# A change to a kernel

A Trainium2 kernel in raw Bass. Each change is traced through the code before it is run; then its result is given, and at the end why.

## The inputs

From the reference program:

~~~python
D_MODEL = 1024
BATCH = 1
SEQ = 256
DEPTH = 1
ATTN_HEADS = 8
ATTN_KV_GROUPS = 2
HEAD_DIM = 64
IDX_HEADS = 4
IDX_DIM = 64
TOPK_MAX = 256
Q_BLOCK = 128
NUM_BUCKETS = 32
MAX_DISTANCE = 128
HGRN_HEADS = 4
HGRN_DIM = 128
HGRN_CHUNK = 64
CONV_W = 512
CONV_K = 3
D_FF = 4 * D_MODEL
ATTN_W = ATTN_HEADS * HEAD_DIM
KV_W = ATTN_KV_GROUPS * HEAD_DIM
HGRN_W = HGRN_HEADS * HGRN_DIM
N_BRANCH = 3
EPS = 1e-6
SPLITS = (ATTN_W, KV_W, KV_W,
          IDX_HEADS * IDX_DIM, IDX_DIM, IDX_HEADS,
          HGRN_W, HGRN_W, HGRN_W, HGRN_W,
          CONV_W, CONV_W, CONV_W,
          N_BRANCH * D_MODEL)
D_IN_PROJ = sum(SPLITS)
DEPTH_2 = 2
CHUNK = 64
QBLOCK = 128
H_FOX = 8
H_CHK = 8
N_LEFT_CHUNKS = 8
BAND = (N_LEFT_CHUNKS + 1) * CHUNK
REL_CLIP = 256
N_REL = CHUNK - 1 + REL_CLIP + 1
FORGET_BIAS = 3.0
H_SB = 8
H_MLA = 8
Q_LORA = 384
KV_LORA = 256
NOPE_DIM = 64
ROPE_DIM = 32
V_DIM = 64
ROPE_THETA = 10000.0
D_FF_2 = 4 * D_MODEL
N_EVEN = (DEPTH_2 + 1) // 2
def setup_inputs(seed=0):
    out = dict(first_inputs(seed))
    for name, value in second_inputs(seed + 1).items():
        if name != "x":
            out[name + "_2"] = value
    return out
def setup_inputs(seed=0):
    import zlib
    import numpy as np
    out = dict(_drawn_inputs(seed))
    spreads = {}
    factors = {'q_norm_g': 8.0,
     'k_norm_g': 8.0,
     'hgrn_norm_g': 8.0,
     'ln_mlp_g': 3.003,
     'norm_mix_2': 2.672,
     'rel_bias_2': 4.986,
     'q_norm_2': 8.0,
     'kv_norm_2': 7.033}
    for name, (base, spread) in spreads.items():
        noise = np.random.default_rng([zlib.crc32(name.encode()), seed]).standard_normal(out[name].shape)
        drawn = base * np.exp(spread * noise) if base else spread * noise
        out[name] = __import__('jax').numpy.asarray(drawn.astype(out[name].dtype))
    for name, factor in factors.items():
        out[name] = (out[name] * factor).astype(out[name].dtype)
    return out
~~~

## The kernel

This version passes the check below. Parts that the changes do not touch are left out, as marked.

~~~python
from contextlib import ExitStack
import concourse.bass as bass
import numpy as np
from concourse import mybir
F32 = mybir.dt.float32
F32R = mybir.dt.float32r
I32 = mybir.dt.int32
ALU = mybir.AluOpType
ACT = mybir.ActivationFunctionType
AX = mybir.AxisListType
P = 128
S = 256
TT = S // P
D = 1024
KT = D // P
UNIT = 1024
RAW = 4
RING = 8
LEAD = 6
EPS = 1e-6
NEG = -1e30
TAKEN = -3e38
FF = 4096
GROUP = 512
PAIRS = (FF // GROUP - 2) // 2
NG = FF // GROUP
HALVES = 2 * NG
HB = 32
# ... lines 29 to 45 left out
    for name, kind, cols in (("aq", "T", 512), ("akv", "T", 260), ("iqk", "F", 384), ("hf", "F", 512),
                             ("hq", "F", 512), ("hi", "T", 512), ("cc", "F", 512), ("ch", "F", 512),
                             ("cb", "F", 512), ("hg", "T", 512)):
# ... lines 49 to 54 left out
    for name, kind, cols in (("fa", "F", 128), ("fq", "F", 512), ("fk", "F", 512), ("fv", "T", 512),
                             ("bv", "T", 512), ("bq", "F", 512), ("bk", "F", 512)):
# ... lines 57 to 61 left out
    for name, kind, cols, nkt in (("sq", "F", 512, KT), ("sk", "F", 512, KT), ("cq", "T", 384, KT),
                                  ("ckv", "T", 288, KT), ("sv", "T", 512, KT), ("uq0", "T", 512, 3),
                                  ("uq1", "T", 256, 3), ("kn", "T", 512, 2), ("vn", "T", 512, 2)):
# ... lines 65 to 77 left out
G_Q, G_K, G_CONV, G_CQ, G_CKV, G_H, G_BF = 48, 49, 50, 62, 65, 67, 68
# ... lines 79 to 81 left out
for _ in range(4):
# ... lines 83 to 89 left out
ARENA = 20744
def model(nc, stream, const, small, pos, relb, rb2, gfin, x_in, scratch, decay, out):
    with ExitStack() as ctx:
# ... lines 93 to 95 left out
        def sem(name):
            if name not in sems:
                sems[name] = ctx.enter_context(nc.semaphore(name))
            return sems[name]
# ... lines 100 to 110 left out
        stat = sb("stat", [P, 256])
        posi = sb("posi", [P, TT], I32)
        arena = sb("arena", [P, ARENA])
        ps = ctx.enter_context(nc.psum_tensor("ps", [P, 8, 512], F32))
        W0, W1, W2, W3 = 4, 5, 6, 7
# ... lines 116 to 125 left out
        def cs(col, n=P):
# ... lines 127 to 169 left out
        gbc = arena[:, 5120:6144]
# ... lines 171 to 198 left out
        qTm = c3(arena[:, 0:2048], a=8)
# ... lines 200 to 205 left out
        junk = qTd.rearrange("p a b -> p (a b)")[:, 0:512]
        kTm = c3(arena[:, 2048:4096], a=8)
        ss = stat[:, 240:244]
        posf = stat[:, 0:2]
        rs = stat[:, 2:4]
        nt = stat[:, 4:6]
        st20 = stat[:, 8:28]
        rs20 = stat[:, 28:48]
        nt20 = stat[:, 48:68]
        mx = stat[:, 68:84]
        nmx = stat[:, 84:100]
        sums = stat[:, 100:116]
        rsum = stat[:, 116:132]
        top8 = stat[:, 132:140]
        wi = stat[:, 140:148].rearrange("p (a b) -> p a b", a=TT)
        g8 = stat[:, 148:149]
        cnq = stat[:, 150:166]
        hdT = stat[:, 200:232]
        bias1 = stat[:, 255:256]
# ... lines 225 to 238 left out
        for n in JOBS:
            pair_of[n] = c % 2
            c += {"M": HALVES, "O": 2}.get(JOBS[n]["kind"], 1)
        la_at = [[(W2 + k // 2, (k % 2) * S) for k in range(3)], [(W2, k * S) for k in range(2)]]
        latent = [[y[:, 1, 0:3, :] for y in Y], [h[:, 0:2, :] for h in hT]]
        G_LAT = (G_CQ, G_CKV)
# ... lines 245 to 262 left out
        steps_ab[29, 0] = [(2, 9)]
        steps_cd = {(24 + n // 2, n % 2): [(3, n)] for n in range(8)}
        steps_cd[24, 0] = [(3, -1), (3, 0)]
        steps_cd[28, 0] = [(3, 8)]
        steps_cd[29, 0] = [(3, 9)]
# ... lines 268 to 273 stand in the diff
            for t in range(TT):
                sp.dma_start(x[:, t, :], x_in[t * P:(t + 1) * P, :]).then_inc(sem(f"x_in{t}"), 16)
            sp.dma_start(cst[:, 0:P], const[:, 0:P]).then_inc(sem("id_in"), 16)
            sp.dma_start(sml[:], small).then_inc(sem("id_in"), 16)
            def load(slot, u):
                sp.dma_start(raw[:, slot, :], stream[u, :, :]).then_inc(sem(f"ld{slot}"), 16)
            def loads(first, last):
                for u in range(first, min(last, -(-first // RAW) * RAW)):
                    sp.wait_ge(sem("lo_done"), u - RAW + 1)
                    load(u % RAW, u)
                first = min(last, -(-first // RAW) * RAW)
                whole = (last - first) // RAW
                if whole:
                    with sp.Fori(0, whole) as r:
                        for slot in range(RAW):
                            sp.wait_ge(sem("lo_done"), r * RAW + (first + slot - RAW + 1))
                            load(slot, r * RAW + (first + slot))
                for u in range(first + whole * RAW, last):
                    sp.wait_ge(sem("lo_done"), u - RAW + 1)
# ... lines 293 to 295 left out
            sp.dma_start(cst[:, P:N_CONST], const[:, P:N_CONST]).then_inc(sem("c_in"), 16)
            sp.dma_start(stat[0:32, 232:240], relb).then_inc(sem("relb_in"), 16)
            sp.dma_start(posi[:], pos).then_inc(sem("p_in"), 16)
# ... lines 299 to 301 left out
            sp.dma_start(Hank2, bass.AP(rb2.tensor, 0, [[1, P], [400, 8], [1, S]])).then_inc(sem("hank"), 16)
            fox = JOBS["fa"]["u0"] // RAW * RAW
            loads(mid_mlp0, fox + 16)
            sp.wait_ge(sem("fx_sum"), 1)
            sp.dma_start(decay, fsum).then_inc(sem("fx_out"), 16)
            loads(fox + 16, fox + 18)
            sp.wait_ge(sem("fx_out"), 16)
            sp.dma_start(bm[:, :, P:3 * P], bass.AP(decay.tensor, 0, [[0, P], [S, 8], [1, S]])).then_inc(sem("fx_all"), 16)
            loads(fox + 18, mid_mlp2)
            sp.dma_start(gbc, bass.AP(gfin.tensor, 0, [[0, P], [1, D]])).then_inc(sem("g_in"), 16)
            loads(mid_mlp2, UNITS)
            for t in range(TT):
# ... lines 314 to 320 stand in the diff
            def three(o, a, b, start, stop):
                pe.matmul(o, a[0], b[0], start=start, stop=False)
                pe.matmul(o, a[0], b[1], start=False, stop=False)
                return pe.matmul(o, a[1], b[0], start=False, stop=stop)
            def wsl(u, a, b):
                return whi[:, u % RING, a:b], wlo[:, u % RING, a:b]
            order = [n for n in JOBS]
            pairs = []
            for n in order:
# ... lines 330 to 336 left out
                elif k == "M":
                    pairs += [((n, h), ("m_sum", HALVES * int(n[3:]) + h + 1)) for h in range(HALVES)]
                else:
                    pairs += [((n, 0), None), ((n, 1), None)]
            idx = {n: i for i, (n, _) in enumerate(pairs)}
# ... lines 342 to 346 left out
            def unit(name, k, X, mid=None):
                j = JOBS[name]
                u = j["u0"] + k
                if k == 0:
                    j["bank"] = pair_free(name)
                pe.wait_ge(sem("lo_done"), u + 1)
                b = j["bank"]
                if j["kind"] == "F":
                    o = ps[:, b + k // 2, (k % 2) * S:(k % 2 + 1) * S]
                    for kt in range(KT):
                        if mid is not None and kt == KT // 2:
                            mid()
                        m = three(o, wsl(u, kt * P, (kt + 1) * P), X(kt), kt == 0, kt == KT - 1)
                else:
                    w = j["cols"]
                    kts = range(k * j["kpu"], min((k + 1) * j["kpu"], j["nkt"]))
                    for t in range(TT):
                        for kt in kts:
                            c = (kt - kts[0]) * w
                            m = three(ps[:, b + t, 0:w], X(kt, t), wsl(u, c, c + w), kt == 0, kt == j["nkt"] - 1)
# ... lines 367 to 371 left out
            def first_two(i, jobs):
                outs = []
                for no, (name, k) in enumerate(jobs):
                    j = JOBS[name]
                    if k == 0:
                        j["bank"] = pair_free(name)
                    outs.append((j["u0"] + k, ps[:, j["bank"] + k // 2, (k % 2) * S:(k % 2 + 1) * S], k == 0))
                for kts in (range(0, KT // 2), range(KT // 2, KT)):
                    for no, (u, o, opens) in enumerate(outs):
                        if kts.start == 0 and no == 1:
                            turn_x(2 * i, 1)
                        pe.wait_ge(sem("lo_done"), u + 1)
                        for kt in kts:
                            if no == 0 and kt % 2 == 0:
                                pe.wait_ge(sem("n_lo"), 8 * i + kt // 2 + 1)
                            a, b = wsl(u, kt * P, (kt + 1) * P), h_all(kt)
                            pe.matmul(o, a[0], b[0], start=opens and kt == 0, stop=kt == KT - 1, skip_group_check=True)
                            pe.matmul(o, a[0], b[1], start=False, stop=kt == KT - 1, skip_group_check=True)
                            m = pe.matmul(o, a[1], b[0], start=False, stop=kt == KT - 1, skip_group_check=True)
# ... lines 391 to 395 left out
            def y_of(slot):
                def f(kt, t):
                    c = slice(t * P, (t + 1) * P)
                    return Y[0][:, slot, kt, c], Y[1][:, slot, kt, c]
                return f
# ... lines 401 to 428 left out
            x_n = arena[:, 0:2048].rearrange("p (a b) -> p a b", a=TT)
# ... lines 430 to 583 left out
            def mlp(i):
                base = JOBS[f"mlp{i}"]["u0"]
                def up_first(u):
                    b = pair_free((f"mlp{i}", 0))
                    for kts in (range(0, KT // 2), range(KT // 2, KT)):
                        for k in range(2):
# ... lines 590 to 597 left out
                            pe.wait_ge(sem("lo_done"), u + k + 1)
# ... lines 599 to 603 left out
                def up(g, u, r=0):
                    if g == 0:
                        up_first(u)
                    for k in range(2 if g == 0 else 0, 4):
# ... lines 608 to 611 left out
                        elif k % 2 == 0:
                            pe.wait_ge(sem("m_sum"), r * 4 + (HALVES * i + half - 1))
# ... lines 614 to 618 left out
                        pe.wait_ge(sem("lo_done"), r * 16 + (u + k + 1))
# ... lines 620 to 623 left out
                def down(g, u, r=0):
                    for k in range(4):
                        if k < 2:
                            pe.wait_ge(sem("m_lo"), r * 4 + (HALVES * i + 2 * g + k + 1))
                        pe.wait_ge(sem("lo_done"), r * 16 + (u + k + 1))
                        half = k // 2
                        for t in range(TT):
                            for q in range(2):
                                kt = 2 * (k % 2) + q
                                m = three(ps[:, W0 + TT * half + t, :], y_of(g % 2)(kt, t),
                                          wsl(u + k, q * 512, (q + 1) * 512),
                                          g == 0 and kt == 0, g == NG - 1 and kt == 3)
                            if g == NG - 1 and k % 2 and t == 0:
                                m.then_inc(sem("acc"), 1)
# ... lines 638 to 643 stand in the diff
                with pe.Fori(0, PAIRS) as r:
# ... lines 645 to 651 stand in the diff
                kh, half, q = k // 4, (k // 2) % 2, k % 2
                if t == 0:
                    if k in (0, 2):
                        j[half] = pair_free((name, half))
                    pe.wait_ge(sem("lo_done"), u + 1)
                for kk in range(2):
                    kt = 2 * q + kk
                    m = three(ps[:, j[half] + t, :], y_of(kh)(kt, t), wsl(u, kk * 512, (kk + 1) * 512),
# ... lines 660 to 664 left out
            def out_job(name, i, a, plan, first):
                for k in range(4):
                    out_part(name, k, 0)
                    steps(plan, first + k, 0)
                    out_part(name, k, 1)
                    steps(plan, first + k, 1)
                pe.wait_ge(sem("y_lo"), Y_DONE[a] + 1)
                for k in (4, 5, 6):
                    out_part(name, k, 0)
                    steps(plan, first + k, 0)
# ... lines 675 to 680 left out
            def spread_rs(i):
                pe.wait_ge(sem("n_rs"), i)
                pe.wait_ge(sem("n_lo"), 8 * i + 4)
                for t in range(TT):
                    m = pe.matmul(ps[:, W3, t * P:(t + 1) * P], rs[:, t:t + 1].to_broadcast([P, P]), cs(C_ID),
# ... lines 686 to 707 left out
            for u, (name, k) in enumerate(seq):
# ... lines 709 to 715 left out
                if u == 5:
                    pe.wait_ge(sem("fx_sum"), 1)
                    for t in range(TT):
                        m = tr(ps[:, W0, 8 * t:8 * t + 8], fsum[:, t * P:(t + 1) * P], 8)
# ... lines 720 to 743 left out
            def sb_sums(p):
                for j in range(2):
                    pe.wait_ge(sem("sb_nl"), 2 * p + j + 1)
                    for n in (sbn_hi, sbn_lo):
                        pe.matmul(ps[:, W0 + j, 0:3 * P], nsuf_r, n[:, j, :], start=False, stop=True,
                                  skip_group_check=True)
                for j in range(2):
                    m = pe.matmul(ps[:, W0 + j, P:S], cs(C_NONE), sbn[:, j, S:S + P], start=False, stop=True,
                                  skip_group_check=True)
# ... lines 753 to 817 left out
        def _(act):
            link_no = [0]
            def link(i):
                link_no[0] += 1
                i.then_inc(sem("act_link"), 1)
                act.wait_ge(sem("act_link"), link_no[0])
# ... lines 824 to 830 left out
            def evac(name, dst, func=ACT.Copy, scale=1.0, wait=None, rows=None):
# ... lines 832 to 843 left out
                if rows is not None:
                    act.wait_ge(sem("n_rs"), rows)
                    act.activation(dst[:, 0, :], src[:, 0, :], func, scale=rs[:, 0:1])
                    act.activation(dst[:, 1, :], src[:, 1, :], func, scale=rs[:, 1:2]).then_inc(sem("evac"), 1)
                    return
                act.activation(dst, src, func, scale=scale).then_inc(sem("evac"), 1)
            def hi_x(i, b):
                act.wait_ge(sem("n_tr"), 4 * i + b + 1)
                for k in (2 * b, 2 * b + 1):
                    m = act.activation(hT[0][:, k, :], ps[:, W0 + b, (k % 2) * S:(k % 2 + 1) * S], ACT.Copy,
                                       scale=sml[:, GAIN[i] + k:GAIN[i] + k + 1])
                m.then_inc(sem("n_hi"), 1)
            def squares(i, half):
                for t in range(TT):
                    c = TT * half + t
                    act.wait_ge(sem("x_ok"), 4 * (i - 1) + c + 1)
                    act.activation(junk, x[:, t, half * 512:(half + 1) * 512], ACT.Square,
                                   accum_out=ss[:, c:c + 1]).then_inc(sem("n_ss"), 1)
                    act.wait_ge(sem("n_ss"), TT + 4 * (i - 1) + c + 1)
# ... lines 863 to 867 left out
            def rsqrt(r, v, ready, count, signal):
                act.wait_ge(sem(ready), count)
                link(act.activation(r, v, ACT.Ln))
                act.activation(r, r, ACT.Exp, scale=-0.5).then_inc(sem(signal), 1)
            def att_step(a, n):
                def exps(n):
# ... lines 874 to 879 left out
                    for j in range(2):
                        m = act.activation(Pb[:, n % 2, j * w:(j + 1) * w], Lb[:, n % 2, j * w:(j + 1) * w], ACT.Exp,
                                           bias=nmx[:, c + j:c + j + 1], accum_out=sums[:, c + j:c + j + 1])
                    m.then_inc(sem("att_exp"), 1)
                def copy(n):
# ... lines 885 to 889 left out
                    act.activation(PTb[:, n % 2, 0:w], ps[:, W2, 0:w], ACT.Copy).then_inc(sem("att_ptc"), 1)
# ... lines 891 to 900 left out
            def y_hi(no, slot):
                for b in range(2):
                    act.wait_ge(sem("y_tr"), 2 * no + b + 1)
                    m = act.activation(Y[0][:, slot, 2 * b:2 * b + 2, :], ps[:, W0 + b, :], ACT.Copy,
                                       scale=sml[:, G_H:G_H + 1])
                    m.then_inc(sem("y_hi"), 1)
            act.preload_act_table_set("natural_log_exp_and_others")
            for t in range(TT):
                act.wait_ge(sem(f"x_in{t}"), 16)
                act.activation(arena[:, 2048 + t * 512:2560 + t * 512], x[:, t, 0:512], ACT.Square,
                               accum_out=ss[:, t:t + 1]).then_inc(sem("n_ss"), 1)
                act.wait_ge(sem("n_ss"), t + 1)
                act.wait_ge(sem("n_v"), t + 1)
                link(act.activation(rs[:, t:t + 1], ss[:, t:t + 1], ACT.Ln, bias=nt[:, t:t + 1], scale=1.0 / D))
                act.activation(rs[:, t:t + 1], rs[:, t:t + 1], ACT.Exp, scale=-0.5).then_inc(sem("n_r"), 1)
# ... lines 916 to 931 left out
            def hi_mixed(b):
                act.wait_ge(sem("mx_tr"), b + 1)
                at = mixed_at(2 * b)
                act.activation(Y8[0][:, at:at + 2, :], ps[:, W0 + b, :], ACT.Copy).then_inc(sem("mx_hi"), 1)
            for u in range(JOBS["wo0"]["u0"]):
# ... lines 937 to 944 left out
                if u in ends:
                    evac(ends[u], *L1[ends[u]])
                    if ends[u][0] == "g":
# ... lines 948 to 950 left out
                        act.activation(g, g, ACT.Exp, scale=-1.0).then_inc(sem("g_ok"), 1)
                if u == 3:
                    act.wait_ge(sem("t5_ps"), 1)
                    act.activation(t5_row, ps[0:8, W0, 0:384], ACT.Copy).then_inc(sem("t5_row"), 1)
# ... lines 955 to 961 left out
                if u == 13:
                    act.wait_ge(sem("qk_tr"), 1)
                    act.activation(kTd, ps[:, W0, 0:S], ACT.Copy, scale=sml[:, G_K:G_K + 1])
                    act.activation(qTd, ps[:, W1:W1 + 2, :].rearrange("p a (b c) -> p (a b) c", b=2), ACT.Copy,
                                   scale=g8).then_inc(sem("qk_T"), 1)
# ... lines 967 to 972 left out
                if u == E_FROM + 1:
                    act.wait_ge(sem("hg_e1"), 1)
                    link(act.activation(hE, hE, ACT.Exp))
                    act.activation(hE, hE, ACT.Ln, bias=bias1).then_inc(sem("hg_ln"), 1)
# ... lines 977 to 983 left out
                if u == E_FROM + 9:
                    act.activation(hE, hE, ACT.Exp, scale=-1.0)
                    act.activation(hX, hX, ACT.Exp, scale=-1.0).then_inc(sem("hg_e2"), 1)
                if H_FROM <= u < H_FROM + 12:
# ... lines 988 to 993 left out
                    if stage == 2:
                        act.wait_ge(sem("hg_o"), hd + 1)
                        act.activation(o_all[:, :, hd * P:(hd + 1) * P],
                                       ps[:, W3, 0:S].rearrange("p (a b) -> p a b", a=TT),
                                       ACT.Copy)
                        for t in range(TT):
                            m = act.activation(up_t[:, t, 0:P], ps[:, W3, t * P:(t + 1) * P], ACT.Square,
                                               accum_out=st20[:, 4 * t + hd:4 * t + hd + 1])
                        m.then_inc(sem("hg_oc"), 1)
                if u == H_FROM + 12:
                    link(act.activation(hE, hgt.rearrange("p a b -> p (a b)"), ACT.Exp, scale=-1.0))
                    link(act.activation(hE, hE, ACT.Ln, bias=bias1))
                    act.activation(hE, hE, ACT.Exp, scale=-1.0).then_inc(sem("hg_sg"), 1)
                    rsqrt(rs20[:, 0:8], nt20[:, 0:8], "hg_v", 1, "hg_r")
# ... lines 1008 to 1020 left out
            def mlp(i):
                base = JOBS[f"mlp{i}"]["u0"]
                def up_crossed(half, u, r=0):
                    b = 2 * ((pair_of[f"mlp{i}"] + half) % 2)
                    act.wait_ge(sem("used"), r * 16 + u)
                    if half >= 2:
                        act.wait_ge(sem("m_sum"), r * 4 + (HALVES * i + half - 1))
                    act.activation(crossed[:, half % 2, :, :], ps[:, b:b + 2, S:2 * S],
                                   ACT.Copy).then_inc(sem("m_cross"), 1)
                def up_hi(half, r=0):
                    g, j = divmod(half, 2)
                    act.wait_ge(sem("m_sq"), r * 4 + (HALVES * i + half + 1))
# ... lines 1033 to 1059 left out
                for g in range(2 + 2 * turns, NG):
                    group(g)
                for k in range(NG * 8 - 4, NG * 8 - 1):
                    hi(base + k + LEAD)
                if i < 2:
                    norm(2 * i + 2, 0)
# ... lines 1066 to 1075 stand in the diff
            base = JOBS["fa"]["u0"]
            def steps(plan, u, part):
                for a, n in plan.get((u, part), ()):
                    att_step(a, n)
            for u in range(29):
# ... lines 1081 to 1092 left out
                if u == 2:
                    act.wait_ge(sem("fx_e"), 1)
                    link(act.activation(fe, fe, ACT.Exp))
                    act.activation(fe, fe, ACT.Ln, bias=bias1[0:8]).then_inc(sem("fx_ln"), 1)
# ... lines 1097 to 1109 left out
            def sb_first(p):
                for j in range(2):
                    act.wait_ge(sem("sb_m"), 2 * p + j + 1)
                    act.activation(sbt[:, j, :], sbt[:, j, :], ACT.Exp).then_inc(sem("sb_e"), 1)
                for j in range(2):
                    act.wait_ge(sem("sb_e"), 2 * p + j + 1)
                    act.activation(sbt[:, j, :], sbt[:, j, :], ACT.Ln, bias=bias1).then_inc(sem("sb_l"), 1)
# ... lines 1117 to 1120 left out
            def sb_second(p):
                act.wait_ge(sem("sb_r"), p + 1)
                act.activation(sba[p], ps[:, W0:W0 + 2, 0:3 * P], ACT.Exp).then_inc(sem("sb_a"), 1)
            def sb_hi(c):
                act.wait_ge(sem("sb_v"), c + 1)
                act.activation(Y[0][:, 0, 2 * c:2 * c + 2, :], c3(ps[:, W2 + c, :], a=2), ACT.Copy).then_inc(sem("sb_hi"), 1)
            def la_squares(c):
                src = (cqt, ckt[:, :, 0:256])[c]
                act.wait_ge(sem("evac"), evac_no[("cq", "ckv")[c]] + 1)
                for t in range(TT):
                    n = src.shape[2]
                    at = 768 * c + t * n
                    m = act.activation(kfl.rearrange("p a b -> p (a b)")[:, at:at + n], src[:, t, :], ACT.Square,
                                       accum_out=st20[:, 2 * c + t:2 * c + t + 1])
                m.then_inc(sem("la_ss"), 1)
            def la_hi(c):
                act.wait_ge(sem("la_tr"), c + 1)
                for kt, (b, col) in enumerate(la_at[c]):
                    m = act.activation(latent[c][0][:, kt, :], ps[:, b, col:col + S], ACT.Copy,
                                       scale=sml[:, G_LAT[c] + kt:G_LAT[c] + kt + 1])
                m.then_inc(sem("la_hi"), 1)
            def ml_copy(c):
                dst, scale = (qTm, 96.0 ** -0.5) if c < 2 else (kTm, 1.0)
                act.wait_ge(sem("ml_tr"), c + 1)
                h, b = 4 * (c % 2), W0 + 2 * (c % 2)
                act.activation(dst[0:96, h:h + 4, :], ps[0:96, b:b + 2, :].rearrange("p a (b c) -> p (a b) c", b=2),
                               ACT.Copy, scale=scale).then_inc(sem("ml_T"), 1)
            for u in range(n3):
# ... lines 1149 to 1162 left out
                if u in (13, 17):
                    c = 0 if u == 13 else 1
                    rsqrt(rs20[:, 2 * c:2 * c + 2], nt20[:, 2 * c:2 * c + 2], "la_v", c + 1, "la_r")
# ... lines 1166 to 1186 left out
            for u in range(n3 + 4, n3 + 7):
                steps(steps_cd, u, 0)
                if u == n3 + 6:
                    o_hi(3, 1)
                hi(base + u + LEAD)
# ... lines 1192 to 1197 stand in the diff
            pool.memset(hA, 0.0)
            pool.memset(hMask, 1.0).then_inc(sem("pl_link"), 1)
            pool.wait_ge(sem("pl_link"), 1)
            pool.memset(c3(hMask, a=NHB)[:, :, 0], 0.0).then_inc(sem("pl_c"), 1)
        @block.vector
        def _(dve):
            link_no = [0]
            def link(i):
                link_no[0] += 1
                i.then_inc(sem("dve_link"), 1)
                dve.wait_ge(sem("dve_link"), link_no[0])
            def lo(u, r=0):
# ... lines 1210 to 1212 left out
                dve.tensor_tensor(wlo[:, u % RING, :], raw[:, u % RAW, :], whi[:, u % RING, :].bitcast(F32),
                                  ALU.subtract).then_inc(sem("lo_done"), 1)
# ... lines 1215 to 1223 left out
            tmp2 = stat[:, 6:8]
            qs = stat[:, 244:246]
            x_n = arena[:, 0:2048].rearrange("p (a b) -> p a b", a=TT)
            def lo_x(i, b):
                dve.wait_ge(sem("n_hi"), 4 * i + b + 1)
                for k in (2 * b, 2 * b + 1):
                    m = dve.scalar_tensor_tensor(hT[1][:, k, :], ps[:, W0 + b, (k % 2) * S:(k % 2 + 1) * S],
                                                 sml[:, GAIN[i] + k:GAIN[i] + k + 1],
                                                 hT[0][:, k, :].bitcast(F32), ALU.mult, ALU.subtract)
                m.then_inc(sem("n_lo"), 1)
            def stats(i):
                dve.wait_ge(sem("n_ss"), TT + 4 * i)
# ... lines 1236 to 1242 stand in the diff
                refine(rs, nt, tmp2, "n_rs")
                dve.wait_ge(sem("n_rs"), i // 2)
            def evac_v(name, dst, scale):
                dve.wait_ge(sem("used"), last_unit(name) + 1)
                b = 2 * pair_of[name]
                dve.scalar_tensor_tensor(dst, ps[:, b:b + 2, :].rearrange("p a (b c) -> p (a b) c", b=2), scale,
# ... lines 1249 to 1255 left out
            def keep_rsB(i):
                dve.wait_ge(sem("rsB_ps"), i)
                link(dve.tensor_copy(rsB, ps[:, W3, 0:S]))
            def att_step(a, n, bias):
# ... lines 1260 to 1268 left out
                for j, h in enumerate(heads(a, n)):
                    m = dve.tensor_tensor_reduce(Lb[:, n % 2, j * w:(j + 1) * w], ps[:, W0 + j, 0:w],
                                                 bias(h, t), 1.0, -3e38, ALU.add, ALU.max, mx[:, c + j:c + j + 1])
                link(m)
                dve.tensor_scalar(nmx[:, c:c + 2], mx[:, c:c + 2], -1.0, None, ALU.mult).then_inc(sem("att_nmx"), 1)
            def att_scale(a, n):
# ... lines 1275 to 1278 left out
                link(dve.reciprocal(rsum[:, c:c + 2], sums[:, c:c + 2]))
# ... lines 1280 to 1283 left out
            def o_lo(a, t):
                dve.wait_ge(sem("o_hi"), 2 * a + t + 1)
                c = slice(t * P, (t + 1) * P)
                dve.tensor_tensor(Y[1][:, Y_SLOT[a], :, c], c3(ps[:, W3, :], a=4),
                                  Y[0][:, Y_SLOT[a], :, c].bitcast(F32), ALU.subtract).then_inc(sem("y_lo"), 1)
            def att_slot(a, n, bias):
                att_step(a, n, bias)
# ... lines 1291 to 1294 left out
            def y_lo(no, slot):
                for b in range(2):
                    dve.wait_ge(sem("y_hi"), 2 * no + b + 1)
                    m = dve.scalar_tensor_tensor(Y[1][:, slot, 2 * b:2 * b + 2, :], c3(ps[:, W0 + b, :], a=2),
# ... lines 1299 to 1301 left out
            def half_squares(t):
                dve.wait_ge(sem(f"x_in{t}"), 16)
                link(dve.tensor_tensor_reduce(arena[:, 3072 + t * 512:3584 + t * 512], x[:, t, 512:D], x[:, t, 512:D],
                                              1.0, 0.0, ALU.mult, ALU.add, ss[:, TT + t:TT + t + 1]))
                dve.tensor_scalar(nt[:, t:t + 1], ss[:, TT + t:TT + t + 1], 1.0 / D, EPS, ALU.mult,
                                  ALU.add).then_inc(sem("n_v"), 1)
            def newton(t):
                r, v, q = rs[:, t:t + 1], tmp2[:, t:t + 1], qs[:, t:t + 1]
                dve.wait_ge(sem("n_ss"), t + 1)
                dve.wait_ge(sem("n_v"), t + 1)
                link(dve.scalar_tensor_tensor(v, ss[:, t:t + 1], 1.0 / D, nt[:, t:t + 1], ALU.mult, ALU.add))
                dve.wait_ge(sem("n_r"), t + 1)
# ... lines 1314 to 1378 left out
            for u in range(JOBS["wo0"]["u0"]):
# ... lines 1380 to 1390 left out
                if u == 7:
# ... lines 1392 to 1398 left out
                    dve.tensor_scalar(nt20, st20, 1.0 / 64, EPS, ALU.mult, ALU.add).then_inc(sem("qk_v"), 1)
# ... lines 1400 to 1455 left out
                if u == E_FROM + 6:
                    end = c32[:, :, HB - 1:HB].to_broadcast([P, 32, HB])
                    dve.tensor_tensor(c3(hX, a=32), end, c32, ALU.subtract).then_inc(sem("hg_c"), 1)
# ... lines 1459 to 1491 left out
                if u == H_FROM + 12:
                    dve.wait_ge(sem("hg_oc"), 4)
                    dve.tensor_scalar(nt20[:, 0:8], st20[:, 0:8], 1.0 / P, EPS, ALU.mult, ALU.add).then_inc(sem("hg_v"), 1)
# ... lines 1495 to 1515 left out
            def residual(r, half, bank, last, rows=False):
                for t in range(TT):
                    if t == 0:
                        dve.wait_ge(sem("acc"), 2 * r + half + 1)
                    else:
                        dve.wait_ge(sem("used"), last + 1)
                    v = x[:, t, half * 512:(half + 1) * 512]
                    if rows:
                        m = dve.scalar_tensor_tensor(v, ps[:, bank + t, :], rs[:, t:t + 1], v, ALU.mult, ALU.add)
                    else:
                        m = dve.tensor_tensor(v, v, ps[:, bank + t, :], ALU.add)
                    m.then_inc(sem("x_ok"), 1)
            for u in range(JOBS["wo0"]["u0"], JOBS["mlp0"]["u0"] - 1):
# ... lines 1529 to 1532 left out
                if u == last_unit("wo0"):
                    residual(0, 0, 2 * pair_of["wo0"], u)
# ... lines 1535 to 1537 left out
            residual(0, 1, 2 * pair_of["wo1"], last_unit("wo1"))
# ... lines 1539 to 1541 left out
            stats(1)
            def mlp(i):
                base = JOBS[f"mlp{i}"]["u0"]
                def up_square(half, r=0):
                    b = 2 * ((pair_of[f"mlp{i}"] + half) % 2)
                    v = summed[:, half % 2, :, :]
                    dve.wait_ge(sem("m_cross"), r * 4 + (HALVES * i + half + 1))
                    dve.tensor_tensor(v, ps[:, b:b + 2, 0:S], crossed[:, half % 2, :, :],
                                      ALU.add).then_inc(sem("m_sum"), 1)
                    dve.wait_ge(sem("m_sum"), r * 4 + (HALVES * i + half + 1))
                    dve.scalar_tensor_tensor(sqr[:, half % 2, :, :], v, 0.0, v, ALU.max,
                                             ALU.mult).then_inc(sem("m_sq"), 1)
                def up_lo(half, r=0):
                    g, j = divmod(half, 2)
                    dve.wait_ge(sem("m_hi"), r * 4 + (HALVES * i + half + 1))
                    dve.tensor_tensor(Y[1][:, g % 2, 2 * j:2 * j + 2, :], sqr[:, half % 2, :, :],
                                      Y[0][:, g % 2, 2 * j:2 * j + 2, :].bitcast(F32),
                                      ALU.subtract).then_inc(sem("m_lo"), 1)
# ... lines 1560 to 1577 left out
                turns = PAIRS if i < 2 else PAIRS - 1
                with dve.Fori(0, turns) as r:
                    group(2, r)
                    group(3, r)
                for g in range(2 + 2 * turns, NG):
# ... lines 1583 to 1599 stand in the diff
            chunked = (cs(C_CK), cst[:, C_Z2:C_Z2 + S])
            bias_of = {1: lambda h, t: bm[:, h, 0:P] if t == 0 else bm[:, h, P:3 * P],
                       2: lambda h, t: bm2[:, h, 0:P] if t == 0 else bm2[:, h, P:3 * P],
                       3: lambda h, t: chunked[t]}
            def steps(plan, u, part):
                for a, n in plan.get((u, part), ()):
                    att_slot(a, n, bias_of[a])
            for u in range(29):
# ... lines 1608 to 1636 left out
                if u == 6:
                    dve.wait_ge(sem("fx_cn"), 1)
                    dve.tensor_copy(cnq, ps[:, W0, 0:16]).then_inc(sem("fx_q"), 1)
# ... lines 1640 to 1657 left out
            def close_out(name, r, between=None):
                p0, u0 = 2 * pair_of[name], JOBS[name]["u0"]
                for k in range(4, 7):
# ... lines 1661 to 1663 left out
                    if k == 5:
                        residual(r, 0, p0, u0 + 5)
# ... lines 1666 to 1668 left out
                residual(r, 1, 2 - p0, u0 + 7)
# ... lines 1670 to 1677 left out
            def sb_first(p):
                dve.wait_ge(sem("sb_z"), p + 1)
                for j in range(2):
                    dve.tensor_scalar(sbt[:, j, :], ps[:, W0 + j, 0:3 * P], 30.0, None, ALU.min).then_inc(sem("sb_m"), 1)
            def sb_second(p):
                for j in range(2):
                    dve.wait_ge(sem("sb_l"), 2 * p + j + 1)
                    dve.tensor_tensor(sbn[:, j, :], sbt[:, j, :], ps[:, W0 + j, 0:3 * P], ALU.max).then_inc(sem("sb_n"), 1)
# ... lines 1686 to 1704 left out
            for u in range(n3):
# ... lines 1706 to 1718 left out
                if u in (12, 16):
                    c = 0 if u == 12 else 1
                    dve.wait_ge(sem("la_ss"), c + 1)
                    dve.tensor_scalar(nt20[:, 2 * c:2 * c + 2], st20[:, 2 * c:2 * c + 2], 1.0 / (384, 256)[c], EPS,
# ... lines 1723 to 1786 left out
                steps(steps_cd, u, 1)
            steps(steps_cd, n3 + 4, 0)
            lo(base + n3 + 3 + LEAD)
            steps(steps_cd, n3 + 5, 0)
            close_out("wob", 4, lambda: o_lo(3, 1))
# ... lines 1792 to 1801 stand in the diff
    def put(col, v):
        c[:, col:col + v.shape[1]] = v
    put(C_ID, np.eye(P))
    put(C_FLIP, np.eye(P)[::-1])
    put(C_TRI, i[:, None] <= i[None, :])
# ... lines 1807 to 1821 left out
def units_of(w, kind, kpu):
    k, cols = w.shape
    w = w.reshape(k // P, P, cols)
    if kind == "F":
        return np.ascontiguousarray(w.reshape(k // P, P, cols // P, P).transpose(2, 1, 0, 3)).reshape(cols // P, P, -1)
    n = -(-(k // P) // kpu)
    out = np.zeros((n, P, UNIT), w.dtype)
    for j in range(n):
        part = w[j * kpu:(j + 1) * kpu].transpose(1, 0, 2)
        out[j, :, :part.shape[1] * cols] = part.reshape(P, -1)
    return out
def layout(a):
# ... lines 1834 to 1837 left out
    mats = {
        "aq": np.ascontiguousarray(w[:, 0:512].reshape(D, 2, 4, 64).transpose(0, 2, 1, 3)).reshape(D, 512),
# ... lines 1840 to 1850 left out
    by_group = a["w_up_attn"][0].reshape(2, 4, 64, D).transpose(1, 0, 2, 3)
    ups = (np.ascontiguousarray(by_group).reshape(512, D), a["w_up_hgrn"][0], a["w_up_conv"][0])
# ... lines 1853 to 1857 left out
    parts = []
    for name, j in JOBS.items():
        if j["kind"] in "TF":
            parts.append(units_of(mats[name], j["kind"], j["kpu"]))
        elif j["kind"] == "O":
            wo = a["w_out_ab_2" if name == "woa" else "w_out_cd_2"][0]
            for kh in range(2):
                for half in range(2):
                    parts.append(units_of(wo[512 * kh:512 * (kh + 1), 512 * half:512 * (half + 1)], "T", 2))
        else:
            up, down = mlps[int(name[3:])]
            ups_ = [units_of(up[:, GROUP * g:GROUP * (g + 1)], "F", KT) for g in range(NG)]
            downs = [np.concatenate([units_of(down[GROUP * g:GROUP * (g + 1), 512 * h:512 * (h + 1)], "T", 2)
# ... lines 1871 to 1909 left out
~~~

## The check

Each version is built for the chip and then run in the instruction-level simulator with its race detector on. The run must end, and the outputs must be finite and agree with the reference within bounds. A version can fail by a data race, a semaphore race, a deadlock, NaN or inf, wrong values, a read of memory that it has not written, or a refusal by the build. The simulator fills memory that was never written with NaN and refuses most reads of bytes that still belong to an earlier tile.

## Change 1, to the kernel above

~~~diff
--- before.py
+++ after.py
@@ -268,6 +268,11 @@
         SB_SCORES = {8: 0, 11: 1, 14: 2, 17: 3}
         SB_SUMS = {u + 2: p for u, p in SB_SCORES.items()}
         MIX_LAST = last_unit(f"u{BRANCHES[2]}1")
+        END_PARTS = [(0, slice(0, 512)), (0, slice(512, D)), (1, slice(0, 512)), (1, slice(512, 768)), (1, slice(768, D))]
+        END_AT = (0, 2, 5)
+        end_ss = stat[:, 8:13]
+        rs_end = stat[:, 244:246]
+        y_end = arena[:, 0:2048].rearrange("p (a b) -> p a b", a=TT)
         GAIN = (G_MIX, G_MLP, G_N2, G_M2, G_N2 + 8, G_M2 + 8)
         @block.sync
         def _(sp):
@@ -314,7 +319,7 @@
                 for half in range(2):
                     sp.wait_ge(sem("y_out"), 2 * t + half + 1)
                     c = slice(half * 512, (half + 1) * 512)
-                    sp.dma_start(out[t * P:(t + 1) * P, c], x[:, t, c]).then_inc(sem("stored"), 16)
+                    sp.dma_start(out[t * P:(t + 1) * P, c], y_end[:, t, c]).then_inc(sem("stored"), 16)
             sp.wait_ge(sem("stored"), 16 * 2 * TT)
         @block.tensor
         def _(pe):
@@ -638,6 +643,28 @@
                         m.then_inc(sem("used"), 1)
                         if g == NG - 1 and k == 2 and i < 2:
                             turn_x(2 * i + 2, 0)
+                def down_last(u):
+                    for t in range(TT):
+                        for half in range(2):
+                            for k in (2 * half, 2 * half + 1):
+                                if t == 0:
+                                    if half == 0:
+                                        pe.wait_ge(sem("m_lo"), HALVES * i + 2 * NG - 1 + k)
+                                    pe.wait_ge(sem("lo_done"), u + k + 1)
+                            whole = slice(0, 512)
+                            parts = (whole,) if half == 0 or t == 0 else (slice(0, S), slice(S, 512))
+                            for k, cols in ((2 * half, (whole,)), (2 * half + 1, parts)):
+                                for c in cols:
+                                    for q in range(2):
+                                        kt = 2 * (k % 2) + q
+                                        y = y_of((NG - 1) % 2)(kt, t)
+                                        w = wsl(u + k, q * 512 + c.start, q * 512 + c.stop)
+                                        for a, b in ((0, 0), (0, 1), (1, 0)):
+                                            end = len(cols) == 2 or ((a, q) == (1, 1) and (k % 2 == 1 or len(parts) == 2))
+                                            m = pe.matmul(ps[:, W0 + TT * half + t, c], y[a], w[b], start=False,
+                                                          stop=end, skip_group_check=len(cols) == 2)
+                                    if k % 2:
+                                        m.then_inc(sem("end_acc"), 1)
                 up(0, base)
                 up(1, base + 4)
                 down(0, base + 8)
@@ -645,7 +672,10 @@
                     for q in range(2):
                         up(2 + q, base + 12 + 8 * q, r)
                         down(1 + q, base + 16 + 8 * q, r)
-                down(NG - 1, base + 8 * NG - 4)
+                if i < 2:
+                    down(NG - 1, base + 8 * NG - 4)
+                else:
+                    down_last(base + 8 * NG - 4)
             def out_part(name, k, t):
                 j = JOBS[name]
                 u = j["u0"] + k
@@ -1066,10 +1096,6 @@
                 if i < 2:
                     norm(2 * i + 2, 1, base + NG * 8 - 1 + LEAD)
                     rsqrt(rs, nt, "n_v", i + 3, "n_r")
-                else:
-                    squares(6, 0)
-                    squares(6, 1)
-                    rsqrt(rs, nt, "n_v", 5, "n_r")
             mlp(0)
             L2 = {"fa": fa.unsqueeze(1), "fv": fv, "bv": bv}
             ends = {last_unit(n): n for n in L2}
@@ -1192,6 +1218,18 @@
             norm(5, 0)
             norm(5, 1, base + n3 + 7 + LEAD)
             mlp(2)
+            for t in range(TT):
+                first, last = END_AT[t], END_AT[t + 1] - 1
+                for i in range(first, last + 1):
+                    _, c = END_PARTS[i]
+                    act.wait_ge(sem("end_x"), i + 1)
+                    act.activation(junk[:, 0:c.stop - c.start], x[:, t, c], ACT.Square,
+                                   accum_out=end_ss[:, i:i + 1]).then_inc(sem("end_sq"), 1)
+                    act.wait_ge(sem("end_sq"), i + 1)
+                act.wait_ge(sem("end_v"), t + 1)
+                r = rs[:, t:t + 1]
+                link(act.activation(r, end_ss[:, last:last + 1], ACT.Ln, bias=nt[:, t:t + 1], scale=1.0 / D))
+                act.activation(r, r, ACT.Exp, scale=-0.5).then_inc(sem("end_r"), 1)
         @block.gpsimd
         def _(pool):
             pool.memset(warm, 1.0).then_inc(sem("pl_w"), 1)
@@ -1236,7 +1274,7 @@
                 link(dve.tensor_tensor(nt, ss[:, 0:2], ss[:, 2:4], ALU.add))
                 if i % 2:
                     link(dve.tensor_scalar(nt, nt, 1.0 / D, EPS, ALU.mult, ALU.add))
-                    link(dve.reciprocal(rs, nt))
+                    link(dve.reciprocal(rs_end if i == 5 else rs, nt))
                     return
                 dve.tensor_scalar(nt, nt, 1.0 / D, EPS, ALU.mult, ALU.add).then_inc(sem("n_v"), 1)
                 dve.wait_ge(sem("n_r"), i // 2 + 2)
@@ -1583,17 +1621,16 @@
                     group(g)
                 for k in range(NG * 8 - 4, NG * 8 - 1):
                     lo(base + k + LEAD)
-                    if k == NG * 8 - 3:
+                    if i < 2 and k == NG * 8 - 3:
                         residual(2 * i + 1, 0, W0, base + k, True)
                 if i < 2:
                     lo_x(2 * i + 2, 0)
                     lo_x(2 * i + 2, 1)
-                residual(2 * i + 1, 1, W2, base + NG * 8 - 1, True)
-                if i < 2:
+                    residual(2 * i + 1, 1, W2, base + NG * 8 - 1, True)
                     lo_x(2 * i + 2, 2)
                     lo_x(2 * i + 2, 3)
                     lo(base + NG * 8 - 1 + LEAD)
-                stats(2 * i + 2)
+                    stats(2 * i + 2)
             mlp(0)
             base = JOBS["fa"]["u0"]
             causal = (cs(C_CM), cst[:, C_Z:C_Z + S])
@@ -1792,10 +1829,34 @@
             mlp(2)
             dve.wait_ge(sem("g_in"), 16)
             for t in range(TT):
+                first, last = END_AT[t], END_AT[t + 1] - 1
+                for i in range(first, last + 1):
+                    _, c = END_PARTS[i]
+                    bank = W0 + TT * (c.start // 512) + t
+                    dve.wait_ge(sem("end_acc"), i + 1)
+                    dve.scalar_tensor_tensor(x[:, t, c], ps[:, bank, c.start % 512:c.start % 512 + c.stop - c.start],
+                                             rs_end[:, t:t + 1], x[:, t, c], ALU.mult, ALU.add).then_inc(sem("end_x"), 1)
+                    if i == last:
+                        dve.wait_ge(sem("end_sq"), last)
+                        v = nt[:, t:t + 1]
+                        if last - first == 2:
+                            link(dve.tensor_tensor(end_ss[:, first:first + 1], end_ss[:, first:first + 1],
+                                                   end_ss[:, first + 1:first + 2], ALU.add))
+                        dve.tensor_scalar(v, end_ss[:, first:first + 1], 1.0 / D, EPS, ALU.mult,
+                                          ALU.add).then_inc(sem("end_v"), 1)
+                    dve.wait_ge(sem("end_x"), i + 1)
+                    m = dve.tensor_tensor(x_n[:, t, c], x[:, t, c], gbc[:, c], ALU.mult)
+                link(m)
+                r, v, q = rs[:, t:t + 1], nt[:, t:t + 1], tmp2[:, t:t + 1]
+                dve.wait_ge(sem("end_sq"), last + 1)
+                dve.wait_ge(sem("end_v"), t + 1)
+                link(dve.scalar_tensor_tensor(q, end_ss[:, last:last + 1], 1.0 / D, v, ALU.mult, ALU.add))
+                dve.wait_ge(sem("end_r"), t + 1)
+                link(dve.scalar_tensor_tensor(q, r, q, r, ALU.mult, ALU.mult))
+                link(dve.tensor_scalar(q, q, -0.5, 1.5, ALU.mult, ALU.add))
                 for half in range(2):
                     c = slice(half * 512, (half + 1) * 512)
-                    dve.scalar_tensor_tensor(x[:, t, c], x[:, t, c], rs[:, t:t + 1], gbc[:, c], ALU.mult,
-                                             ALU.mult).then_inc(sem("y_out"), 1)
+                    dve.tensor_scalar(x_n[:, t, c], x_n[:, t, c], r, q, ALU.mult, ALU.mult).then_inc(sem("y_out"), 1)
 def constants():
     i = np.arange(P)
     c = np.zeros((P, N_CONST), np.float32)
~~~

### Trace

1. Hunks in order.
 - Names: `END_PARTS` (five column parts), `END_AT`, `end_ss` = stat 8:13, `rs_end` = stat 244:246, `y_end` = arena 0:2048.
 - Sync: the stores read `y_end` instead of `x`.
 - PE: `down_last` on banks 4..7, using `m_lo`, `lo_done` and the new `end_acc`; it replaces the last `down` when i = 2, so `used` and `acc` get no increments there.
 - ACT: `squares(6, ...)` and the last `rsqrt` go; a tail with `end_x`, `end_sq`, `end_v`, `end_r` comes.
 - DVE: `stats(5)` writes `rs_end`; `residual` and `stats(6)` go for i = 2; the tail does residual, gain, statistics and scaling into `x_n`.

2. `down_last` waits. For i = 2, HALVES = 16, NG = 8: `HALVES * i + 2 * NG - 1 + k` gives 47 for k = 0 and 48 for k = 1. The old `HALVES * i + 2 * g + k + 1` with g = 7 gives 47 and 48. `lo_done` is waited to u+1 and u+2 before half 0, and to u+3 and u+4 before half 1. At t = 1 all four units have been waited for. Closed.

3. Is a signal missing once `used` stops? The last down is units base+60..63. A unit base+63 placed in an 8-deep ring replaces base+55, an up unit that still increments `used`. Nothing loaded replaces 60..63. The waits of the removed `residual` and `rsqrt` go with them. The visible ACT and DVE calls past the end of the stream stay as they were. The bodies of `hi` and part of `lo` are left out. No printed remaining wait needs the lost counts.

4. Arithmetic of `down_last`. For t = 0, half 0: k = 0, 1, q = 0, 1 gives kt = 0..3, weights `q * 512 + c.start`, three products each, the same as `three`. `end` is true only at a = 1, q = 1, k = 1, the old kt = 3. For t = 1, half 1, `parts` is (0:256, 256:512). Unit k = 2 runs whole and stops at a = 1, q = 1. Unit k = 3 then runs six matmuls on 0:256 and six on 256:512, with start False, stop True and `skip_group_check` True. The written bits are set, so they add. Weight columns are q*512+0:256 and q*512+256:512. Values are right.

5. `end_acc` counts. The increment sits inside `for c in cols`, under `if k % 2`. Increments: (t0,h0) 1, (t0,h1) 2, (t1,h0) 3, (t1, 512:768) 4, (t1, 768:1024) 5. This is the order of `END_PARTS`. Matmuls complete in program order by the Trainium skill's TensorE page, so each count covers its part.

6. Banks against the DVE reads. `bank = W0 + TT * (c.start // 512) + t` gives:
 - part 0: bank 4, while PE goes on to 6;
 - part 1: bank 6, while PE goes on to 5;
 - part 2: bank 5, while PE goes on to 7;
 - part 3: 4+2+1 = 7, columns 0:256;
 - part 4: bank 7, columns 256:512.
 Part 3 starts after `dve.wait_ge(sem("end_acc"), 4)`. At that count PE still has six matmuls for bank 7, columns 256:512. Does anything order them? PE has no wait in that stretch, since `if t == 0` guards every wait. DVE waits for 4, not 5. The bytes are disjoint, but both accesses cover all 128 partitions of one bank. The Trainium skill's PSUM page says a TensorE write and a VectorE read of one bank and quadrant collide even at disjoint columns, and that the guard must be by bank. Nothing closes this.

7. Could DVE always be late? Its previous work is part 2: one read of bank 5 after `end_acc` 3, then a multiply. Between counts 3 and 4 PE runs six 512-column and six 256-column matmuls, so DVE may well be parked at the wait when 4 arrives. It then reads 256 columns while PE streams six more matmuls. Delay from t = 0's tail could shift it, but no semaphore guarantees that shift. The overlap is unordered.

8. `rs_end` = stat 244:246 is the same memory as `qs`, used by DVE's `newton` at the start. It is written by `link(dve.reciprocal(rs_end if i == 5 else rs, nt))` and read by the same engine in the tail. ACT can then write `rs[:, t]` without meeting a residual read. Closed by the link.

9. `end_ss` overlays st20 0:5. Its last printed use is `la_squares`, read by DVE before `la_v`, which ACT waits for. In the tail ACT writes column i after `end_x` i+1. At t = 0 DVE waits `end_sq` 1 and reads column 0. At t = 1 it waits `end_sq` 4, adds column 3 into 2 under a link, and makes v. ACT takes column 1 or 4 as the last part with bias nt after `end_v`. All squares are counted once.

10. Newton: q = ss_last/D + v, then r*q*r, then 1.5 - 0.5 q, all linked, with `end_r` waited before r is read. The output is x*g*r*q. This is x*rsqrt(ss_last/D + v)*g with one refinement, and the `tensor_scalar` takes two fp32 [P, 1] scalars, both legal.

11. Deadlock? DVE gives `end_x` 2 before it waits `end_sq` 1; ACT needs `end_x` 1 for that. ACT waits `end_v` 1, given before DVE waits `end_sq` 2. At t = 1, `end_x` 5 precedes `end_sq` 4, which needs only `end_x` 4. No cycle.

12. `x_n` on arena 0:2048. Was it free during the last down? PE's `turn_x(2 * i + 2, 0)` inside the last down of mlp 0 and 1 belongs to the next norm, and `x_n` serves the first norm, but the body that writes it is left out. Earlier PE reads of it precede `end_acc` 1. `gbc` at 5120:6144 lies apart and `g_in` is waited. The last product is linked before the scaling, and earlier ones are on the same in-order queue. The stores wait `y_out` 2t+half+1, given after each half is written, and `y_end` names the same bytes.

13. Five new semaphores are added; the total cannot be formed from the printed lines.

14. Weighing. Values, counts and progress hold. The one fault found is step 6: DVE's read of bank 7, columns 0:256, against PE's accumulation into bank 7, columns 256:512, ordered by nothing. It does not corrupt bytes by address, so it fails only if bank granularity is checked; the check names a PSUM bank conflict as a data race. The printed kernel otherwise separates these signals by bank. The forecast is a data race by bank conflict at part 3, with doubt left only over whether disjoint columns are flagged.

Verdict before the run: it fails with a data race (chance of passing: 42 in 100).

### Result

The version failed with a data race.

~~~text
PsumBankConflict: PSUM bank conflict (core 0): DVE READ(ps) and the earlier PE WRITE(ps) both use PSUM bank 7, partitions 0-31, and nothing orders them: the earlier instruction is PE instruction #5659 and engine DVE is only synchronized with PE instructions through #5653.
Prior Instruction I-5429 :  PE Matmult out=[dt.float32@ps_set+3840:[[4096, 128], [1, 256]]] in=[dt.float32r@whi_set+2816:[[8192, 128], [1, 256]], dt.float32r@y_lo_set+1920:[[2048, 128], [1, 128]]] start_tensor_calc=False stop_tensor_calc=True tile_size=(128, 128) tile_position=(0, 0)  update:S[end_acc]++1
Current Instruction I-9162 : DVE TensorScalarPtr wait:S[end_acc]>=4 out=[dt.float32@x_set+1536:[[2048, 128], [1, 256]]] in=[dt.float32@ps_set+3584:[[4096, 128], [1, 256]], dt.float32@stat_set+245:[[256, 128], [1, 1]], dt.float32@x_set+1536:[[2048, 128], [1, 256]]] op0=AluOpType.mult reverse0=False op1=AluOpType.add reverse1=False apply_transpose=False is_tensor_scalar_addr=False is_scalar_tensor_tensor=True is_tensor_tensor_scan=False negate_second_output=False  update:S[end_x]++1
~~~

## Trying a fix

Step 6 found this fault. DVE instruction I-9162 passes at `end_acc` 4 and reads bank 7; I-5429, PE #5659, is the sixth matmul after #5653 and carries increment 5. The guard must cover the bank, so part 3 has to wait for 5.

~~~diff
--- before.py
+++ after.py
@@ -1834,5 +1834,5 @@
                     _, c = END_PARTS[i]
                     bank = W0 + TT * (c.start // 512) + t
-                    dve.wait_ge(sem("end_acc"), i + 1)
+                    dve.wait_ge(sem("end_acc"), i + 1 if i < 3 else len(END_PARTS))
                     dve.scalar_tensor_tensor(x[:, t, c], ps[:, bank, c.start % 512:c.start % 512 + c.stop - c.start],
                                              rs_end[:, t:t + 1], x[:, t, c], ALU.mult, ALU.add).then_inc(sem("end_x"), 1)
~~~

Parts 3 and 4 now both start after increment 5, the last PE write to bank 7; parts 0 to 2 lie in banks PE has left. PE waits for nothing in the tail, so the higher count cannot deadlock, and five increments exist. ACT and DVE still handle the two column parts in turn. The remaining risk is a fault hidden behind this one, such as the reuse of `x_n` or `junk`, whose neighbours are partly left out. Chance of passing: 88 in 100.

The patched version passed the check.

The run confirms that waiting for `end_acc` 5 cures the bank conflict with no second fault in the simulator; the patched version was not run on a chip. It gives up the overlap of DVE's addition of part 3 with PE's last six matmuls, and keeps the five parts. The forecast's "PE waits for nothing in the tail" is too wide: `down_last` waits at t = 0, though for nothing that the DVE tail signals.

## Why change 1 failed

The deciding rule, in the Trainium skill's PSUM page, is that a TensorE write and a VectorE read must be kept apart by bank and quadrant, not by bytes. Before the change, `residual` took whole banks: it waited for `acc` at t = 0 and for the unit's last `used` at t = 1, each given after PE's last matmul on the bank. A chip would be harmed whenever the accesses overlap: the page measures a collision error and mostly wrong reads, even at disjoint columns.

The trace in hindsight. Step 6 decided it, and the patched version bears it out. Steps 2, 5 and 11 hold when recounted. One clause of step 14 is false: the printed check does not name a PSUM bank conflict as a data race. Its list has a data race but no bank conflict, and it is the result that counts the conflict as one. The result settles the doubt in step 14: disjoint columns are flagged. It also settles step 7 for the checker, which objects because nothing orders the pair. Steps 3 and 12 rested partly on left-out bodies and step 13 on a total that could not be formed. The patched version keeps the new tail otherwise, so those doubts did not fail there.

To carry over. When a change splits one accumulated PSUM bank into column parts and signals each part separately, check whether PE still writes that bank after the early signal. Disjoint columns do not separate its write from a VectorE or ScalarE access to the same bank and quadrant.
